# Ordering of the mask unpacking and the row clearing on the GpSimd queue ahead of the dilated attention

A Trainium2 kernel in raw Bass, reviewed for correctness before it was run.

## The reference

~~~python
import math
import jax, jax.numpy as jnp
from jax import lax
import numpy as np
D_MODEL = 1024
BATCH = 1
SEQ = 512
DEPTH = 1
D_MIX = D_MODEL
GLA_WIDTH = D_MIX // 2
GLA_HEADS = 4
GLA_DK = GLA_WIDTH // 2 // GLA_HEADS
GLA_DV = GLA_WIDTH // GLA_HEADS
GLA_RANK = 16
GLA_TAU = 16.0
GLA_CHUNK = 64
DSA_WIDTH = D_MIX - GLA_WIDTH
DSA_HEADS = 8
DSA_DH = DSA_WIDTH // DSA_HEADS
DSA_PATTERN = ((128, 1), (512, 4), (2048, 16))
DSA_BLOCK = 128
REL_BUCKETS = 32
REL_MAX_DIST = 2048
D_FF = 4 * D_MODEL
EPS = 1e-6
NEG = -1e30
IN_SPLITS = (
    GLA_HEADS * GLA_DK,
    GLA_HEADS * GLA_DK,
    GLA_WIDTH,
    GLA_WIDTH,
    GLA_RANK,
    DSA_WIDTH,
    DSA_WIDTH,
    DSA_WIDTH,
)
D_IN = sum(IN_SPLITS)
def rmsnorm(x, g):
    xf = x.astype(jnp.float32)
    y = xf * lax.rsqrt(jnp.mean(xf * xf, axis=-1, keepdims=True) + EPS)
    return (y * g.astype(jnp.float32)).astype(x.dtype)
def t5_bucket(dist):
    max_exact = REL_BUCKETS // 2
    n = np.maximum(dist, 0)
    large = max_exact + (np.log(np.maximum(n, 1) / max_exact)
                         / math.log(REL_MAX_DIST / max_exact)
                         * (REL_BUCKETS - max_exact)).astype(np.int32)
    large = np.minimum(large, REL_BUCKETS - 1)
    return np.where(n < max_exact, n, large).astype(np.int32)
def gla_mixer(q, k, v, glog):
    B, S, H, dk = q.shape
    dv = v.shape[-1]
    C = GLA_CHUNK
    n = S // C
    f32 = jnp.float32
    q = (q.astype(f32) * dk ** -0.5).reshape(B, n, C, H, dk)
    k = k.astype(f32).reshape(B, n, C, H, dk)
    v = v.astype(f32).reshape(B, n, C, H, dv)
    b = jnp.cumsum(glog.astype(f32).reshape(B, n, C, H, dk), axis=2)
    b_last = b[:, :, -1]
    q_dec = q * jnp.exp(b)
    k_inv = k * jnp.exp(-b)
    k_end = k * jnp.exp(b_last[:, :, None] - b)
    causal = jnp.tril(jnp.ones((C, C), dtype=bool))
    att = jnp.einsum('bnihk,bnjhk->bnhij', q_dec, k_inv)
    att = jnp.where(causal, att, 0.0)
    o_intra = jnp.einsum('bnhij,bnjhv->bnihv', att, v)
    inc = jnp.einsum('bnjhk,bnjhv->bnhkv', k_end, v)
    def step(state, inp):
        decay, upd = inp
        return decay[..., None] * state + upd, state
    _, s_prev = lax.scan(step, jnp.zeros((B, H, dk, dv), f32),
                         (jnp.exp(b_last).swapaxes(0, 1), inc.swapaxes(0, 1)))
    s_prev = s_prev.swapaxes(0, 1)
    o_inter = jnp.einsum('bnihk,bnhkv->bnihv', q_dec, s_prev)
    return (o_intra + o_inter).reshape(B, S, H, dv)
def dilated_branch(q, k, v, rel_bias, window, dilation):
    B, S, H, Dh = q.shape
    L = DSA_BLOCK
    span = window // dilation
    unit = dilation * L
    Sp = -(-S // unit) * unit
    n = Sp // dilation
    nb = n // L
    f32 = jnp.float32
    def to_sub(t):
        t = jnp.pad(t, ((0, 0), (0, Sp - S), (0, 0), (0, 0)))
        return t.reshape(B, n, dilation, H, Dh).transpose(0, 2, 3, 1, 4)
    def band(t):
        tb = jnp.pad(t, ((0, 0), (0, 0), (0, 0), (L, 0), (0, 0))).reshape(B, dilation, H, nb + 1, L, Dh)
        return jnp.concatenate([tb[:, :, :, :-1], tb[:, :, :, 1:]], axis=4)
    qb = to_sub(q).reshape(B, dilation, H, nb, L, Dh)
    kb = band(to_sub(k))
    vb = band(to_sub(v))
    steps = L + np.arange(L)[:, None] - np.arange(2 * L)[None, :]
    in_band = (steps >= 0) & (steps <= span)
    key_idx = np.arange(nb)[:, None, None] * L + np.arange(2 * L)[None, None, :] - L
    mask = jnp.asarray(in_band[None] & (key_idx >= 0))
    bias = jnp.transpose(rel_bias[t5_bucket(steps * dilation)], (2, 0, 1)).astype(f32)
    s = jnp.einsum('bdhcqe,bdhcke->bdhcqk', qb, kb).astype(f32) + bias[:, None]
    s = jnp.where(mask, s, NEG)
    m = jnp.max(s, axis=-1, keepdims=True)
    p = jnp.exp(s - m)
    den = jnp.sum(p, axis=-1, keepdims=True)
    o = jnp.einsum('bdhcqk,bdhcke->bdhcqe', p, vb.astype(f32)) / den
    lse = (m + jnp.log(den))[..., 0]
    o = o.reshape(B, dilation, H, n, Dh).transpose(0, 3, 1, 2, 4).reshape(B, Sp, H, Dh)[:, :S]
    lse = lse.reshape(B, dilation, H, n).transpose(0, 3, 1, 2).reshape(B, Sp, H)[:, :S]
    return o, lse
def dilated_mixer(q, k, v, rel_bias):
    q = q * DSA_DH ** -0.5
    outs, lses = [], []
    for window, dilation in DSA_PATTERN:
        o, lse = dilated_branch(q, k, v, rel_bias, window, dilation)
        outs.append(o)
        lses.append(lse)
    w = jax.nn.softmax(jnp.stack(lses, axis=0), axis=0)
    return jnp.sum(w[..., None] * jnp.stack(outs, axis=0), axis=0)
def first_inputs(seed: int = 0) -> dict:
    key = jax.random.key(seed)
    ks = jax.random.split(key, 16)
    f32 = jnp.float32
    nrm = lambda k, shape, scale: jax.random.normal(k, shape, f32) * scale
    return {
        "x": jax.random.normal(ks[0], (BATCH, SEQ, D_MODEL), f32),
        "attn_norm_g": 1.0 + nrm(ks[1], (DEPTH, D_MODEL), 0.02),
        "w_in": nrm(ks[2], (DEPTH, D_MODEL, D_IN), D_MODEL ** -0.5),
        "gla_gate_w2": nrm(ks[3], (DEPTH, GLA_RANK, GLA_HEADS * GLA_DK), GLA_RANK ** -0.5),
        "gla_gate_b": nrm(ks[4], (DEPTH, GLA_HEADS * GLA_DK), 0.1),
        "gla_norm_g": 1.0 + nrm(ks[5], (DEPTH, GLA_WIDTH), 0.02),
        "rel_bias": nrm(ks[6], (REL_BUCKETS, DSA_HEADS), 0.1),
        "w_out": nrm(ks[7], (DEPTH, D_MIX, D_MODEL), D_MIX ** -0.5),
        "mlp_norm_g": 1.0 + nrm(ks[8], (DEPTH, D_MODEL), 0.02),
        "w_ff1": nrm(ks[9], (DEPTH, D_MODEL, D_FF), D_MODEL ** -0.5),
        "w_ff2": nrm(ks[10], (DEPTH, D_FF, D_MODEL), D_FF ** -0.5),
        "final_norm_g": 1.0 + nrm(ks[11], (D_MODEL,), 0.02),
    }
def first_block(x, attn_norm_g, w_in, gla_gate_w2, gla_gate_b, gla_norm_g, rel_bias,
              w_out, mlp_norm_g, w_ff1, w_ff2, final_norm_g):
    B, S, _ = x.shape
    split_at = [int(i) for i in np.cumsum(IN_SPLITS)[:-1]]
    h = x
    for l in range(DEPTH):
        nx = rmsnorm(h, attn_norm_g[l])
        proj = jnp.einsum('bsd,dp->bsp', nx, w_in[l])
        gq, gk, gv, gr, glow, dq, dk_, dv_ = jnp.split(proj, split_at, axis=-1)
        gate_pre = (jnp.einsum('bsr,rk->bsk', glow, gla_gate_w2[l]) + gla_gate_b[l]).astype(jnp.float32)
        glog = jax.nn.log_sigmoid(gate_pre) / GLA_TAU
        o_a = gla_mixer(gq.reshape(B, S, GLA_HEADS, GLA_DK),
                        gk.reshape(B, S, GLA_HEADS, GLA_DK),
                        gv.reshape(B, S, GLA_HEADS, GLA_DV),
                        glog.reshape(B, S, GLA_HEADS, GLA_DK))
        o_a = o_a * lax.rsqrt(jnp.mean(o_a * o_a, axis=-1, keepdims=True) + EPS)
        o_a = o_a * gla_norm_g[l].astype(jnp.float32).reshape(GLA_HEADS, GLA_DV)
        o_a = o_a.reshape(B, S, GLA_WIDTH) * jax.nn.silu(gr.astype(jnp.float32))
        o_b = dilated_mixer(dq.reshape(B, S, DSA_HEADS, DSA_DH),
                            dk_.reshape(B, S, DSA_HEADS, DSA_DH),
                            dv_.reshape(B, S, DSA_HEADS, DSA_DH),
                            rel_bias).reshape(B, S, DSA_WIDTH)
        mixed = jnp.concatenate([o_a, o_b], axis=-1).astype(h.dtype)
        h = h + jnp.einsum('bsm,md->bsd', mixed, w_out[l])
        nm = rmsnorm(h, mlp_norm_g[l])
        a = jnp.square(jax.nn.relu(jnp.einsum('bsd,df->bsf', nm, w_ff1[l])))
        h = h + jnp.einsum('bsf,fd->bsd', a, w_ff2[l])
    return rmsnorm(h, final_norm_g)
SB_HEADS = 8
SB_HEAD_DIM = 64
SB_WIDTH = SB_HEADS * SB_HEAD_DIM
Q_BLOCK = 128
HG_HEADS = 4
HG_KEY_DIM = 128
HG_VAL_DIM = 128
HG_KEY_WIDTH = HG_HEADS * HG_KEY_DIM
HG_WIDTH = HG_HEADS * HG_VAL_DIM
HG_CHUNK = 64
MIX_WIDTH = SB_WIDTH + HG_WIDTH
FFN_HIDDEN = -(-8 * D_MODEL // (3 * 256)) * 256
IN_SIZES = (SB_WIDTH, SB_WIDTH, SB_WIDTH, HG_KEY_WIDTH, HG_KEY_WIDTH,
            HG_WIDTH, HG_WIDTH, D_MODEL, D_MODEL)
IN_WIDTH = sum(IN_SIZES)
def rms_norm(x, g):
    xf = x.astype(jnp.float32)
    y = xf * lax.rsqrt(jnp.mean(xf * xf, axis=-1, keepdims=True) + EPS)
    return (y * g.astype(jnp.float32)).astype(x.dtype)
def split_cols(t, sizes):
    idx, acc = [], 0
    for s in sizes[:-1]:
        acc += s
        idx.append(acc)
    return jnp.split(t, idx, axis=-1)
def stick_breaking_attention(q, k, v):
    seq = q.shape[2]
    scale = SB_HEAD_DIM ** -0.5
    outs = []
    for blk in range(seq // Q_BLOCK):
        t0 = blk * Q_BLOCK
        end = t0 + Q_BLOCK
        qb, kb, vb = q[:, :, t0:end], k[:, :, :end], v[:, :, :end]
        z = jnp.einsum('bhtd,bhsd->bhts', qb, kb).astype(jnp.float32) * scale
        t_idx = t0 + jnp.arange(Q_BLOCK)[:, None]
        s_idx = jnp.arange(end)[None, :]
        causal = s_idx < t_idx
        sp = jnp.where(causal, jax.nn.softplus(z), 0.0)
        rest = lax.cumsum(sp, axis=3, reverse=True) - sp
        w = jnp.where(causal, jnp.exp(jax.nn.log_sigmoid(z) - rest), 0.0)
        outs.append(jnp.einsum('bhts,bhsd->bhtd', w.astype(vb.dtype), vb))
    return jnp.concatenate(outs, axis=2)
def hgrn2_mixer(q_in, f_in, i_in, g_in, lb, norm_g):
    B, S, _ = q_in.shape
    n_chunks = S // HG_CHUNK
    f = lb + (1.0 - lb) * jax.nn.sigmoid(f_in.astype(jnp.float32))
    log_f = jnp.log(f)
    key = 1.0 - f
    q = jax.nn.silu(q_in.astype(jnp.float32))
    val = i_in.astype(jnp.float32)
    def to_chunks(t):
        return t.reshape(B, n_chunks, HG_CHUNK, HG_HEADS, -1).transpose(1, 0, 3, 2, 4)
    mask = jnp.tril(jnp.ones((HG_CHUNK, HG_CHUNK), dtype=bool))[:, :, None]
    def step(state, xs):
        qc, kc, vc, gc = xs
        b = jnp.cumsum(gc, axis=2)
        diff = b[:, :, :, None, :] - b[:, :, None, :, :]
        decay = jnp.exp(jnp.where(mask, diff, -jnp.inf))
        attn = jnp.einsum('bhtk,bhsk,bhtsk->bhts', qc, kc, decay)
        o_intra = jnp.einsum('bhts,bhsv->bhtv', attn, vc)
        o_inter = jnp.einsum('bhtk,bhkv->bhtv', qc * jnp.exp(b), state)
        b_last = b[:, :, -1:, :]
        new_state = jnp.exp(b_last[:, :, 0, :])[..., None] * state + \
            jnp.einsum('bhsk,bhsv->bhkv', kc * jnp.exp(b_last - b), vc)
        return new_state, o_intra + o_inter
    s0 = jnp.zeros((B, HG_HEADS, HG_KEY_DIM, HG_VAL_DIM), jnp.float32)
    _, o = lax.scan(step, s0, (to_chunks(q), to_chunks(key), to_chunks(val), to_chunks(log_f)))
    o = o.transpose(1, 0, 3, 2, 4).reshape(B, S, HG_HEADS, HG_VAL_DIM)
    o = rms_norm(o, norm_g)
    gate = jax.nn.silu(g_in.astype(jnp.float32)).reshape(B, S, HG_HEADS, HG_VAL_DIM)
    return (o * gate).reshape(B, S, HG_WIDTH).astype(q_in.dtype)
def hybrid_layer(x, norm1_g, w_in, q_norm_g, k_norm_g, lb, hg_norm_g, w_branch, w_out,
                 norm2_g, w_gate, w_up, w_down):
    B, S, _ = x.shape
    xn = rms_norm(x, norm1_g)
    proj = xn @ w_in
    q_sb, k_sb, v_sb, q_hg, f_hg, i_hg, g_hg, gate_sb, gate_hg = split_cols(proj, IN_SIZES)
    def heads(t):
        return t.reshape(B, S, SB_HEADS, SB_HEAD_DIM).transpose(0, 2, 1, 3)
    q = rms_norm(heads(q_sb), q_norm_g)
    k = rms_norm(heads(k_sb), k_norm_g)
    o_sb = stick_breaking_attention(q, k, heads(v_sb))
    o_sb = o_sb.transpose(0, 2, 1, 3).reshape(B, S, SB_WIDTH)
    o_hg = hgrn2_mixer(q_hg, f_hg, i_hg, g_hg, lb, hg_norm_g)
    y_sb = o_sb @ w_branch[:SB_WIDTH]
    y_hg = o_hg @ w_branch[SB_WIDTH:]
    mixed = jax.nn.sigmoid(gate_sb) * y_sb + jax.nn.sigmoid(gate_hg) * y_hg
    h = x + mixed @ w_out
    hn = rms_norm(h, norm2_g)
    ffn = (jax.nn.silu(hn @ w_gate) * (hn @ w_up)) @ w_down
    return h + ffn
def second_inputs(seed: int = 0) -> dict:
    key = jax.random.key(seed)
    ks = jax.random.split(key, 13)
    n = jax.random.normal
    f32 = jnp.float32
    return {
        "x": n(ks[0], (BATCH, SEQ, D_MODEL), f32),
        "norm1_g": 1.0 + 0.02 * n(ks[1], (DEPTH, D_MODEL), f32),
        "w_in": n(ks[2], (DEPTH, D_MODEL, IN_WIDTH), f32) * D_MODEL ** -0.5,
        "q_norm_g": 1.0 + 0.02 * n(ks[3], (DEPTH, SB_HEAD_DIM), f32),
        "k_norm_g": 1.0 + 0.02 * n(ks[4], (DEPTH, SB_HEAD_DIM), f32),
        "lb_table": 0.5 * n(ks[5], (DEPTH + 1, HG_KEY_WIDTH), f32),
        "hg_norm_g": 1.0 + 0.02 * n(ks[6], (DEPTH, HG_VAL_DIM), f32),
        "w_branch": n(ks[7], (DEPTH, MIX_WIDTH, D_MODEL), f32) * SB_WIDTH ** -0.5,
        "w_out": n(ks[8], (DEPTH, D_MODEL, D_MODEL), f32) * D_MODEL ** -0.5,
        "norm2_g": 1.0 + 0.02 * n(ks[9], (DEPTH, D_MODEL), f32),
        "w_ffn_gate": n(ks[10], (DEPTH, D_MODEL, FFN_HIDDEN), f32) * D_MODEL ** -0.5,
        "w_ffn_up": n(ks[11], (DEPTH, D_MODEL, FFN_HIDDEN), f32) * D_MODEL ** -0.5,
        "w_ffn_down": n(ks[12], (DEPTH, FFN_HIDDEN, D_MODEL), f32) * FFN_HIDDEN ** -0.5,
    }
def second_block(x, norm1_g, w_in, q_norm_g, k_norm_g, lb_table, hg_norm_g, w_branch, w_out,
              norm2_g, w_ffn_gate, w_ffn_up, w_ffn_down):
    lower_bounds = jnp.cumsum(jax.nn.softmax(lb_table.astype(jnp.float32), axis=0), axis=0)
    h = x
    for layer in range(DEPTH):
        h = hybrid_layer(h, norm1_g[layer], w_in[layer], q_norm_g[layer], k_norm_g[layer],
                         lower_bounds[layer], hg_norm_g[layer], w_branch[layer], w_out[layer],
                         norm2_g[layer], w_ffn_gate[layer], w_ffn_up[layer], w_ffn_down[layer])
    return h
def setup_inputs(seed=0):
    out = dict(first_inputs(seed))
    for name, value in second_inputs(seed + 1).items():
        if name != "x":
            out[name + "_2"] = value
    return out
def reference(
    x, attn_norm_g, w_in, gla_gate_w2, gla_gate_b, gla_norm_g, rel_bias, w_out, mlp_norm_g,
    w_ff1, w_ff2, final_norm_g, norm1_g_2, w_in_2, q_norm_g_2, k_norm_g_2, lb_table_2,
    hg_norm_g_2, w_branch_2, w_out_2, norm2_g_2, w_ffn_gate_2, w_ffn_up_2, w_ffn_down_2,
):
    x = first_block(
        x, attn_norm_g, w_in, gla_gate_w2, gla_gate_b, gla_norm_g, rel_bias, w_out, mlp_norm_g,
        w_ff1, w_ff2, final_norm_g,
    )
    return second_block(
        x, norm1_g_2, w_in_2, q_norm_g_2, k_norm_g_2, lb_table_2, hg_norm_g_2, w_branch_2,
        w_out_2, norm2_g_2, w_ffn_gate_2, w_ffn_up_2, w_ffn_down_2,
    )
_drawn_inputs = setup_inputs
def setup_inputs(seed=0):
    import zlib
    import numpy as np
    out = dict(_drawn_inputs(seed))
    spreads = {}
    factors = {'gla_norm_g': 5.605,
     'rel_bias': 4.231,
     'mlp_norm_g': 2.961,
     'norm1_g_2': 4.21,
     'q_norm_g_2': 28.356,
     'k_norm_g_2': 27.544,
     'lb_table_2': 3.498,
     'hg_norm_g_2': 8.0,
     'norm2_g_2': 13.297}
    for name, (base, spread) in spreads.items():
        noise = np.random.default_rng([zlib.crc32(name.encode()), seed]).standard_normal(out[name].shape)
        drawn = base * np.exp(spread * noise) if base else spread * noise
        out[name] = __import__('jax').numpy.asarray(drawn.astype(out[name].dtype))
    for name, factor in factors.items():
        out[name] = (out[name] * factor).astype(out[name].dtype)
    return out
~~~

## The kernel before

This version failed with a data race:

~~~text
RaceCondition: Single-core race (core 0)
WRITE(qD_77) without proper synchronization with prior op READ(cu_f_75) which is Pool instruction #10, but this WRITE is only synchronized with Pool instructions through #5.
Prior Instruction I-704 :  PL TensorCopy wait:S[masks_in]>=16 out=[dt.uint8@marks_50_set:[[896, 128], [1, 896]]] in=[dt.float32@cu_f_75_set:[[2816, 128], [1, 896]]] 
Current Instruction I-708 :  PL Memset wait:S[band_half]>=32 out=[dt.float32@qD_77_set:[[2048, 128], [1, 2048]]] mode=Const constant=0 
~~~

Parts that the change does not touch are left out, as marked.

~~~python
import math
from contextlib import ExitStack
import numpy as np
import concourse.bass as bass
from concourse import mybir
F32 = mybir.dt.float32
F32R = mybir.dt.float32r
U8 = mybir.dt.uint8
ALU = mybir.AluOpType
ACT = mybir.ActivationFunctionType
P = 128
S = 512
D = 1024
NT = S // P
EPS = 1e-6
NEG = -1e30
BIG = 3e38
FF1 = 4096
FF2 = 2816
UC = 256
PIECE = 1024
HL = 5
RAWS = 3
EARLY = 8
PAGE = 2048
DOWN = [(0, 8), (8, 16), (16, 22)]
SEVEN = [(0, S, 0, 0, "even"), (0, 0, UC, 2, "even_sum"), (1, 0, 5 * UC, 1, "odd"), (2, S, 2 * UC, 0, "odd_sum"),
         (2, 0, 6 * UC, 2, "odd"), (1, S, 4 * UC, 1, "odd_sum"), (3, 0, 3 * UC, 0, "odd_sum")]
SEVEN_GROUPS = 3
SEVENS = [("f2", 0), ("f2", 1), ("f2", 2), ("dn", 0), ("dn", 1), ("dn", 2)]
AHEAD = [("f1", 0), ("f1", 1), ("f1", 2), ("gu", 0), ("gu", 1), ("gu", 2)]
OPENS = (0, 1, 2, 5)
LAST = (0, 1, 2, 3, 4, 6, 5)
CLOSES = (4, 2, 5, 6)
PAIR_STEP = 3 * 0.12 / 0.681
PART = {"even": (0, UC), "even_sum": (UC, 2 * UC), "odd_sum": (2 * UC, 5 * UC), "odd": (5 * UC, 7 * UC)}
BAND = (S, P)
SHARED = {
# ... lines 39 to 45 left out
NAMED = {step: name for name, steps in SHARED.items() for step in steps}
# ... lines 47 to 79 left out
NATURAL = {"vG", "vD", "vS", "vH"}
SPARE = {("kG", 1), ("qS", 3), ("vS", 2)}
# ... lines 82 to 215 left out
def build_program(nc, A, out):
    with ExitStack() as ctx:
        plan = Plan()
        at, sems = {}, {}
        def new_sem(name):
            return ctx.enter_context(nc.semaphore(str(name)))
        pe, dve, act, pool, sp = (Lane(e, at, sems, new_sem) for e in (nc.tensor, nc.vector, nc.scalar, nc.gpsimd, nc.sync))
        top = [(nc.sbuf_base + 63) // 64 * 64]
        places = {}
# ... lines 225 to 245 left out
        WH = [sb(f"WH{i}", PIECE, F32R) for i in range(HL)]
        WL = [sb(f"WL{i}", PIECE, F32R) for i in range(HL)]
        RAW = [sb(f"RAW{i}", PIECE) for i in range(RAWS)]
        NH, NL = rows_of("NH", 8, F32R), rows_of("NL", 8, F32R)
# ... lines 250 to 275 left out
        AT = [sb(f"AT{i}", 1280) for i in range(2)]
# ... lines 277 to 281 left out
        band = nc.dram_tensor("band", (8, 2 * S), F32, kind="Internal")
# ... lines 283 to 323 left out
        ps = [ctx.enter_context(nc.psum_tensor(f"bank{i}", [P, S], F32))[:, :] for i in range(8)]
        GB, FB, OB = ps[0:3], ps[3:7], ps[7]
# ... lines 326 to 349 left out
        ADDED = 9
# ... lines 351 to 384 left out
        T_D = plan.start("qD")
# ... lines 386 to 388 left out
        ORDER = [(hp, rows) for hp in range(4) for rows in (((2, 0),), ((0, 0), (1, P)), ((3, 0),))]
        WIDTH = [sum((i + 1) * P for i, _ in rows) for hp, rows in ORDER]
        LONGEST, MIDDLE = NT * P, ((2, 0),)
        NA = len(ORDER)
        TASKS = [(h, n) for h in range(4) for n in range(8)]
# ... lines 394 to 442 left out
        T_DS = plan.start("qS") + 8
# ... lines 444 to 791 left out
        def scalar():
# ... lines 793 to 888 left out
            def gla(c):
# ... lines 890 to 916 left out
                for hh in range(2):
                    yield gla_time(c, 12 + hh) + 0.1
                    act.wait_ge(("gla_128", c, hh))
                    if c:
                        act.wait_ge(("gla_sum", hh))
                    act.wait_ge(("masks",))
                    b = bank_of("gla_128", c, hh)
                    e.activation(AT[hh][:, 512:640], b[:, 0:P], ACT.Copy)
# ... lines 925 to 1211 left out
        def vector():
# ... lines 1213 to 1329 left out
            def gla(c):
# ... lines 1331 to 1336 left out
                if c == 0:
                    yield gla_time(c, 0) - 0.05
                    dve.wait_ge(("masks",))
                    for i in range(2):
                        e.memset(AT[i][:, 0:S], 0.0).then_inc(*dve.sig("gla_zero", i))
                yield gla_time(c, 1)
                dve.wait_ge(("gla_a", c, 3))
                e.scalar_tensor_tensor(gp, gp, 0.0, ee, ALU.min, ALU.subtract).then_inc(*dve.sig("gla_log", c))
                dve.wait_ge(("gla_log", c), ("masks",))
                if c:
                    dve.wait_ge(("gla_a", 0, 5), ("gla_decay", 0, 64, 0), ("gla_decay", 0, 128, 0))
# ... lines 1348 to 1379 left out
                for hh in range(2):
                    a = AT[hh]
                    dve.wait_ge(("gla_diag", c, hh), ("masks",), ("gla_sum", hh) if c else ("gla_zero", hh))
                    e.copy_predicated(a[:, 0:S].rearrange("p (j t) -> p j t", j=NT),
                                      gla_mask.unsqueeze(1).to_broadcast([P, NT, P]),
# ... lines 1385 to 1430 left out
            def dilated():
                for s in range(NA + 3):
# ... lines 1433 to 1435 left out
                    if s >= 3:
                        heads_out("dil", s - 3, lambda hp: mixed[:, 4 + hp, :], [("band_stored",)])
                    if 1 <= s <= NA:
                        dve.wait_ge(("dil_e", s - 1))
# ... lines 1440 to 1655 left out
            def hgrn():
                def scan(h, c, dst, waits):
                    dve.wait_ge(("masks",), ("hf_log", h), *waits)
                    n = {64: 0, 128: 1, 256: 2}[c]
                    e.tensor_tensor_scan(dst, reset[n], hB[:, h, :], 0.0, ALU.mult, ALU.add).then_inc(*dve.sig("hg_scan", h, c))
# ... lines 1661 to 1737 left out
                def stores():
# ... lines 1739 to 1742 left out
                    for i, (h, n) in enumerate(TASKS):
                        yield h_time(i + 1, 1.5)
                        a, bank = ATh[h % 2], bank_of("hg_prod", i)
                        dve.wait_ge(("hg_prod", i), ("masks",))
                        if n:
                            dve.wait_ge(("hg_keep", i - 1))
# ... lines 1749 to 1764 left out
                        yield h_time(8 * h + 13, 1.75)
                        root_better(key, bank_of(*bank), hn[2], unit=8.0)
                        give(bank, ("dve_root", key, 1))
                        yield h_time(8 * h + 15, 1.7)
                        root_last(key, hn[1], hn[2])
                        dve.wait_ge(("dve_root", key, 3))
                        e.tensor_tensor(hn[1], OB, hn[1], ALU.mult).then_inc(*dve.sig("hg_normed", h))
                        ob["free"] = ("hg_normed", h)
                        yield h_time(8 * h + 16, 1.6)
                        dve.wait_ge(("hg_normed", h), ("gate", "hg", h))
                        e.tensor_tensor(mixed2[:, 4 + h, :], mixed2[:, 4 + h, :], hn[1], ALU.mult).then_inc(*dve.sig("hg_out", h))
                return [prepare(h) for h in range(4)] + [turned(), decays(), vals(), stores(), norms()]
            def gate_sigmoids():
                def one_(t):
                    u = t.i % 2
                    yield due(t)
                    dve.wait_ge(("product", "tile", t.g), ("scale", "second"))
                    if t.i >= 2:
                        dve.wait_ge(("sigmoid_v", ("gs", t.i - 2)))
                    else:
                        dve.wait_ge(*stick_end)
                    e.tensor_tensor(gx[u], bank_for(t), rs, ALU.mult).then_inc(*dve.sig("evac_v", t.g))
                    yield due(t, 6.0)
                    sigmoid_dve(("gs", t.i), gx[u], gate[t.i])
                return [one_(t) for t in plan.stage["gs"]]
            def branches():
                for t in plan.stage["br0"]:
                    yield t.v1 + 1.0
                    dve.wait_ge(("product", "tile", t.g), ("sigmoid", ("gs", t.i)))
                    e.tensor_tensor(gate[t.i], bank_for(t), gate[t.i], ALU.mult).then_inc(*dve.sig("evac_v", t.g))
                for t in plan.stage["br1"]:
                    yield t.v1 + 1.0
                    n = 8 + t.i
                    dve.wait_ge(("product", "tile", t.g), ("sigmoid", ("gs", n)))
                    e.tensor_tensor(gate[n], bank_for(t), gate[n], ALU.mult).then_inc(*dve.sig("evac_v", t.g))
                    dve.wait_ge(("evac_v", t.g))
                    e.tensor_tensor(gate[t.i], gate[t.i], gate[n], ALU.add).then_inc(*dve.sig("mixed_gl", t.i))
                    yield t.v1 + 1.4
                    dve.wait_ge(hi("gated", t.i), hi("mixed2", 7), ("mixed_gl", t.i))
                    e.tensor_tensor(ml[:, t.i, :], gate[t.i], mh[:, t.i, :].bitcast(F32),
                                    ALU.subtract).then_inc(*dve.sig(*lo("gated", t.i)))
            def swiglu(g):
                def gate(t):
                    u = 2 * ((t.i // 2) % 3)
                    x, e_ = ft2[u], ft2[u + 1]
                    yield due(t)
                    dve.wait_ge(("product", "tile", t.g), ("scale", "ffn"))
                    if t.i >= 6 or g:
                        g0, k0 = (g, t.i // 2 - 3) if t.i >= 6 else (g - 1, t.i // 2 + 5)
                        dve.wait_ge(*(("pair_low", 3 + g0, k0 // 2, part) for part in PART))
                    e.tensor_tensor(x, bank_for(t), rs, ALU.mult).then_inc(*dve.sig("evac_v", t.g))
                    yield due(t, 5.0)
                    sigmoid_dve((("gu", g), t.i), x, e_)
                    dve.wait_ge(("sigmoid_v", (("gu", g), t.i)))
                    e.tensor_tensor(x, x, rs, ALU.mult).then_inc(*dve.sig("swi_a", g, t.i))
                    yield due(t, 9.0)
                    dve.wait_ge(("sigmoid", (("gu", g), t.i)), ("swi_a", g, t.i))
                    e.tensor_tensor(x, x, e_, ALU.mult).then_inc(*dve.sig("swi_b", g, t.i))
                def up(t):
                    k = (t.i // 2) % 8
                    x = ft2[2 * ((t.i // 2) % 3)]
                    yield up_time(t, 0.0)
                    dve.wait_ge(("product", "tile", t.g), ("swi_b", g, t.i - 1))
                    e.tensor_tensor(x, bank_for(t), x, ALU.mult).then_inc(*dve.sig("evac_v", t.g))
                    j = k // 2
                    T1, T2, T3, T4 = (sums2[:, i * UC:(i + 1) * UC] for i in range(4))
                    def rest(part, x):
                        lo_, hi_ = PART[part]
                        dve.wait_ge(("pair_high", 3 + g, j, part))
                        e.tensor_tensor(AL1[j][:, lo_:hi_], x, AH1[j][:, lo_:hi_].bitcast(F32),
                                        ALU.subtract).then_inc(*dve.sig("pair_low", 3 + g, j, part))
                    def difference(n, to, a, b, *waits):
                        dve.wait_ge(*waits)
                        e.tensor_tensor(to, a, b, ALU.subtract).then_inc(*dve.sig("pair_sum", 3 + g, j, n))
                    if k % 2 == 0:
                        yield up_time(t, 0.6)
                        back = [("pair_low", 3 + g, j - 1, "odd_sum") if j else ("pair_low", 2 + g, 3, "odd_sum")]
                        difference(0, T1, x[:, UC:], x[:, 0:UC], ("evac_v", t.g), *back)
                        yield up_time(t, 1.2)
                        rest("even", x[:, 0:UC])
                        yield up_time(t, 3.5)
                        rest("even_sum", T1)
                    else:
                        x1 = ft2[2 * ((k - 1) % 3)]
                        yield up_time(t, 0.6)
                        difference(1, T2, x[:, UC:], T1, ("evac_v", t.g), ("pair_sum", 3 + g, j, 0))
                        difference(2, T3, x[:, UC:], x1[:, UC:])
                        difference(3, T4, x[:, 0:UC], T2, ("pair_sum", 3 + g, j, 1))
                        yield up_time(t, 1.2)
                        rest("odd", x)
                        yield up_time(t, 3.5)
                        rest("odd_sum", sums2[:, UC:4 * UC])
                return [up(t) if t.i % 2 else gate(t) for t in plan.stage["gu", g]]
            streams = [prologue(), early_low(), sums("attn"), root("attn", mean_time["attn"]), bands(), low_rank()]
            streams += [put("qG", qG, 0.125), put("kG", kG)]
            streams += silu_gate("gG", lambda i: mixed[:, i, :], lambda i: g_gla[:, i:i + 1], gt_, [])
            streams += [gla(0), gla(1), put("qD", qD, -0.125, [("rows_cleared", "dil")]), put("kD", kD)]
            streams += [mixed_split("mixed", k, T_A1 - 2.0 + 0.2 * k, []) for k in range(4)]
            streams += [dilated(), to_h("wo0", "wo0", lambda k: x_in(k)[-1])]
            streams += [mixed_split("mixed", k, dil_done(k - 4), []) for k in range(4, 8)]
            streams += [to_h("wo1", "mlp", lambda k: ("h", "wo0", k)), sums("mlp")]
            streams += [operand_row("mlp", "n_mlp", k, square_time("mlp", k), g_mlp, [("h", "mlp", k)]) for k in range(4)]
            streams += [operand_row("mlp", "n_mlp", k, plan.start(("f1", 0)) + 1.0 + 0.1 * k, g_mlp, [("h", "mlp", k)])
                        for k in range(4, 8)]
            streams += [root("mlp", mean_time["mlp"]), gain_product()]
            for g in range(4):
                streams += relu2(g)
                if g < SEVEN_GROUPS:
                    streams += [*quarter_rests(g), seven_out(g)]
                else:
                    streams += [to_h(("f2", g), "second", lambda k, b=g - 1: ("h", ("f2", b), k))]
            streams += [sums("second")]
            streams += [operand_row("second", "n_second", k, square_time("second", k), g_fn, [("h", "second", k)]) for k in range(8)]
            streams += [root_second(), lower_bound(), *qk_norm("qS", qS, 0), *qk_norm("kS", kS, 1), stick()]
            streams += silu_gate("hq", lambda i: hq[:, i, :], lambda i: one, hs, [("one",)])
            streams += hg_f()
            streams += silu_gate("hg", lambda i: mixed2[:, 4 + i, :], lambda i: g_hg, hs, [])
            streams += [*hgrn(), *gate_sigmoids()]
            streams += [mixed_split("mixed2", k, mixed2_done(k), []) for k in range(8)]
            streams += [branches(), to_h("wo2", "ffn", lambda k: ("h", "x2", k)), sums("ffn")]
            streams += [operand_row("ffn", "n_ffn", k, square_time("ffn", k), g_n2, [("h", "ffn", k)]) for k in range(8)]
            streams += [root("ffn", mean_time["ffn"])]
            for g in range(3):
                streams += swiglu(g)
                streams += [*quarter_rests(3 + g), seven_out(3 + g)]
            yield from merge(*streams)
        toep_of = [0, 1, 1, 2, 2, 3, 3, 3]
        scale_of = {"n_attn": "attn", "n_mlp": "mlp", "n_second": "second", "n_ffn": "ffn"}
        def gpsimd():
            e = pool.e
            def lows():
                for p, (u, k, m) in enumerate(plan.pieces):
                    if p in firsts or plan.step(p) is not None:
                        continue
                    yield low_time(p)
                    st, name, i, kt, cols, k0 = plan.units[u]
                    n = m * cols
                    src = A[name] if i is None else A[name][i]
                    pool.wait_ge(("high_negated", p))
                    e.dma_start(WL[p % HL][:, 0:n], src[:, k * cols:(k + m) * cols],
                                accum_op=ALU.add).then_inc(*pool.sig(f"low_added{p % HL}", p, by=16))
            def quarter_sums(u):
                p, s = plan.first[u], plan.sevens.index(u) % 2
                c = plan.quarter(u)
                A12, A22, S1, A11, A21 = (quarters[s][:, i * c:(i + 1) * c] for i in range(5))
                S4, S2 = quarters_s[:, 0:c], quarters_s[:, c:2 * c]
                def add(key, to, a, b, op, *waits):
                    pool.wait_ge(*waits)
                    e.tensor_tensor(to, a, b, op).then_inc(*pool.sig("quarter_sum", u, key))
                n = plan.sevens.index(u)
                g, f1 = n // 4, plan.stage[AHEAD[n // 4]]
                if g < 3:
                    early = {0: (0, 0, 0.5, 1.5, 2.5), 1: (3.5, 4.5, 6, 6.5, 7)} if g == 0 else {0: (0, 0.5, 1, 2, 2.5), 1: (3, 4, 6, 6.5, 7)}
                    moments = early.get(n % 4)
                else:
                    moments = ({0: (2, 2, 4, 4, 6), 1: (8, 8, 14, 14, 15)} if g < 5 else
                               {0: (0, 0, 2, 2, 4), 1: (6, 6, 10, 10, 11)}).get(n % 4)
                def moment(i):
                    if n % 4 > 1:
                        return seven_back(p) + (-0.24, 0.8, 2.37, 3.41, 4.45)[i] * plan.seventh(u)
                    return due(f1[int(moments[i])], (8.0 if g > 2 and (n % 4, i) == (1, 4) else 0.9) + 7.6 * (moments[i] % 1))
                def ahead(i):
                    if n % 4 < 2:
                        m = int(moments[i])
                        pool.wait_ge(("product", "tile", f1[m].g) if m == moments[i] else
                                     ("pair_low", g, m // 2, "odd_sum" if m % 2 else "even_sum"))
                yield moment(0)
                ahead(0)
                add("S1", S1, A22, A21, ALU.add, (f"quarters_2{s}", u), (f"quarters_1{s}", u))
                yield moment(1)
                ahead(1)
                add("S3", A21, A11, A21, ALU.subtract, ("quarter_sum", u, "S1"))
                yield moment(2)
                ahead(2)
                back = [("low_sum", plan.first[plan.sevens[n - 1]] + 2)] if n else []
                add("A12 + A11", S4, A12, A11, ALU.add, *back)
                yield moment(3)
                ahead(3)
                add("S4", S4, S4, S1, ALU.subtract, ("quarter_sum", u, "A12 + A11"))
                yield moment(4)
                ahead(4)
                add("S2", S2, S1, A11, ALU.subtract)
            def zeros():
                yield -60.0
                e.memset(rs, 0.0).then_inc(*pool.sig("zeros"))
            def highs():
                for p in sorted(loaded):
                    yield split_time(p)
                    u, k, m = plan.pieces[p]
                    st, name, i, kt, cols, k0 = plan.units[u]
                    u0, k0, m0 = plan.pieces[p - HL]
                    pool.wait_ge(("product", "block", u0, k0 + m0 - 1))
                    e.dma_start(WH[p % HL][:, 0:m * cols], A[name][i][:, k * cols:(k + m) * cols]).then_inc(
                        *pool.sig(f"high_loaded{p % HL}", p, by=16))
            def masks():
                yield 50.0
                pool.wait_ge(("masks_in",))
                e.tensor_copy(marks, cu_f[:, 0:7 * P])
                e.tensor_copy(diag_mask, cu_f[:, 7 * P:9 * P])
                e.tensor_copy(resets, cu_f[:, 9 * P:]).then_inc(*pool.sig("masks"))
                pool.wait_ge(("band_stored",))
                e.memset(qD, 0.0)
                e.memset(mixed[:, 4:8, :], 0.0).then_inc(*pool.sig("rows_cleared", "dil"))
            def cleared():
                yield plan.start("qS") + 3.0
                pool.wait_ge(("product", "tile", plan.stage["f2", 3][-1].g))
                for i in range(4):
                    yield plan.start("qS") + 3.0 + i
                    e.memset(qS[:, i, :], 0.0)
                    o = e.memset(mixed2[:, i, :], 0.0)
                o.then_inc(*pool.sig("rows_cleared", "stick"))
            yield from merge(zeros(), highs(), lows(), masks(), cleared(), *(quarter_sums(u) for u in plan.sevens))
        def sync():
            e = sp.e
            def weights():
                last = {}
                for p, (u, k, m) in enumerate(plan.pieces):
                    if p in loaded:
                        continue
                    if plan.step(p) is not None:
                        continue
                    r = raw_slot[p]
                    q = last.get(r)
                    last[r] = p
                    yield -29.0 + 2 * p if q is None else max(low_time(q) + 1.8 if q in after else split_time(q) + 0.1, split_time(p) - 20.0)
                    st, name, i, kt, cols, k0 = plan.units[u]
                    src = A[name] if i is None else A[name][i]
                    if q is not None:
                        sp.wait_ge(low(q) if q in firsts else ("high", q))
                    if st == "br0":
                        sp.wait_ge(("turn", 3))
                    e.dma_start(RAW[r][:, 0:m * cols], src[:, k * cols:(k + m) * cols]).then_inc(*sp.sig(f"raw{r}", p, by=16))
            def quarter_weights():
                for s, u in enumerate(plan.sevens):
                    if s in (0, 1, 12, 13):
                        yield plan.start(AHEAD[s // 4]) + 2.0 + 4.0 * (s % 2)
                        sp.wait_ge(*((("h", "wo0", 7), ("dil_out", 3)) if s < 2 else [("product", "tile", plan.stage["wo2"][-1].g)]))
                    else:
                        p = plan.first[plan.sevens[s - 2]]
                        yield low_time(p + 3) + 1.2
                        sp.wait_ge(*(("low_sum", p + i) for i in (0, 1, 3)), ("quarter_sum", plan.sevens[s - 2], "S2"))
                    src, q = A[plan.units[u][1]][plan.units[u][2]], quarters[s % 2]
                    c = plan.quarter(u)
                    e.dma_start(q[:, 0:2 * c], src[:, 0:2 * c]).then_inc(*sp.sig(f"quarters_2{s % 2}", u, by=16))
                    e.dma_start(q[:, 3 * c:5 * c], src[:, 2 * c:4 * c]).then_inc(*sp.sig(f"quarters_1{s % 2}", u, by=16))
            def inputs():
                for i in (3, 5, 7):
                    yield -27.0 + i
                    e.dma_start(hT[:, i, :], x_src[:, i, :]).then_inc(*sp.sig(f"x{i}", by=16))
                yield -12.0
                e.dma_start(rel, A["rel_aug"]).then_inc(*sp.sig("rel", by=16))
                e.dma_start(gw2, A["gate_w2"]).then_inc(*sp.sig("gate_w2", by=16))
                for i, n in enumerate(BAND):
                    e.dma_start(onehot[i][:, 0:n], A["onehot"][:, i * S:i * S + n]).then_inc(*sp.sig(f"onehot{i}", by=16))
                for half, n in enumerate(BAND):
                    yield 24.8 + half
                    sp.wait_ge(("band_rows", half))
                    e.dma_start(band.ap()[:, half * S:half * S + n], rows[half][:, 0:n]).then_inc(*sp.sig("band_half", half, by=16))
                at["band_stored",] = at["band_half", 1]
                yield 30.0
                e.dma_start(cu_f, A["c_masks"]).then_inc(*sp.sig("masks_in", by=16))
            def toeplitz():
                for i, (h0, h1) in enumerate([(0, 1), (1, 3), (3, 5), (5, 8)]):
                    yield gla_time(1, 12.5) if i < 2 else T_A1 - 0.9
                    sp.wait_ge(("band_stored",))
                    if i < 2:
                        sp.wait_ge(("gla_keep", 1, 0, 64), ("gla_keep", 1, 1, 64), ("gla_64", 1, 1), ("gla_diag", 1, 1))
                    else:
                        sp.wait_ge(("gla_end",))
                    src = bass.AP(tensor=band.ap().tensor, offset=2 * S * h0, ap=[[1, P], [2 * S, h1 - h0], [1, S]])
                    e.dma_start(toep[:, h0:h1, :], src).then_inc(*sp.sig(f"toep{i}", by=16))
            def outputs():
                for t in plan.stage["dn", 2]:
                    yield t.v1 + 1.1
                    if t.i < 7:
                        sp.wait_ge(("h", ("dn", 2), t.i))
                        e.dma_start(out[t.i], hT[:, t.i, :]).then_inc(*sp.sig("out", t.i, by=16))
                    else:
                        u = plan.sevens[-1]
                        sp.wait_ge(("h_part", u, 6))
                        e.dma_start(out[7][:, UC:], hT[:, 7, UC:]).then_inc(*sp.sig("out", 7, by=16))
                        sp.wait_ge(("h_part", u, 5))
                        e.dma_start(out[7][:, 0:UC], hT[:, 7, 0:UC]).then_inc(*sp.sig("out", 8, by=16))
                yield plan.end + 100
                sp.wait_ge(("out", 8))
            yield from merge(weights(), quarter_weights(), inputs(), toeplitz(), outputs())
        for _ in merge(tensor(), scalar(), vector(), gpsimd(), sync()):
            pass
def t5_bucket(dist):
    half = 16
    n = np.maximum(dist, 0)
    large = half + (np.log(np.maximum(n, 1) / half) / math.log(2048 / half) * (32 - half)).astype(np.int32)
    return np.where(n < half, n, np.minimum(large, 31)).astype(np.int32)
def constants():
    i = np.arange(P)
    f = np.zeros((P, 4 * P + S), np.float32)
    f[:, 0:P] = np.eye(P)
    f[:, P:2 * P] = 1.0 / 1024
    f[:, 2 * P:3 * P] = np.eye(P)[::-1]
    f[:, 3 * P:4 * P] = (i[:, None] // 64 == i[None, :] // 64) / 64.0
    f[:, 4 * P:] = BIG
    f[:, 4 * P + 3 * P:] = np.where(i[None, :] < i[:, None], BIG, NEG)
    u = np.zeros((P, 10 * P + 3 * S), np.float32)
    s, t = i[:, None], i[None, :]
    for n in range(7):
        m = 1 << n
        level = (s // (2 * m) == t // (2 * m)) & (s % (2 * m) < m)
        later = np.flatnonzero(i % (2 * m) >= m)
        u[:, n * P:n * P + 64] = level[:, later]
        u[:, n * P + 64:(n + 1) * P] = level[::-1, later]
    u[:, 7 * P:8 * P] = s == t
    u[:, 8 * P:9 * P] = s[::-1] == t
    u[:, 9 * P:10 * P] = (s // 64 == t // 64) & (s <= t)
    for n, c in enumerate((64, 128, 256)):
        u[:, 10 * P + n * S:10 * P + (n + 1) * S] = (np.arange(S) % c != 0)[None, :]
    d = np.arange(2 * S) - (P - 1)
    count = (d >= 0) * ((d <= 128).astype(int) + (d % 4 == 0) + (d % 16 == 0))
    oh = np.zeros((33, 2 * S), np.float32)
    oh[t5_bucket(d), np.arange(2 * S)] = d >= 0
    oh[32] = np.where(count > 0, np.log(np.maximum(count, 1)), NEG)
    return f, u, oh
def lay_out(x):
    def cols(v, n):
        return np.asarray(v).reshape(n, P).T
    def cut(w, kt, c):
        K, N = w.shape
        v = w.reshape(K // (kt * P), kt, P, N // c, c).transpose(0, 3, 2, 1, 4)
        return np.ascontiguousarray(v.reshape(-1, P, kt * c))
    f, u, oh = constants()
    a = {"c_f32": f, "c_masks": u, "onehot": oh}
    w_in = x["w_in"][0]
    x_t = x["x"][0].T.reshape(8, P, S).transpose(1, 0, 2).reshape(P, 8 * S)
    a["w_in"] = cut(np.concatenate([w_in[:, 0:512], w_in[:, 768:1536], w_in[:, 1552:3088]], 1), 8, UC)
    a["w_vg"] = cut(np.concatenate([w_in[:, 512:768], w_in[:, 1536:1552]], 1), 8, UC + 16)[0]
    wo = x["w_out"][0]
    a["w_out"] = cut(wo, 4, 512)
    a["w_ff1"] = cut(x["w_ff1"][0], 8, UC)
    def quartered(v):
        n = v.shape[-1] // UC
        v = v.reshape(-1, P, n // 2, 2, 2, P).transpose(0, 1, 3, 4, 2, 5)
        return np.ascontiguousarray(v[:, :, ::-1]).reshape(-1, P, n * UC)
    a["w_ff2"] = quartered(cut(x["w_ff2"][0], 8, UC)[:4 * SEVEN_GROUPS])
    a["w_ff2_last"] = cut(x["w_ff2"][0], 8, UC)[4 * SEVEN_GROUPS:]
    a["w_in_2"] = cut(x["w_in_2"][0], 8, UC)
    a["w_vs"] = cut(np.ascontiguousarray(x["w_in_2"][0][:, 1024:1536]), 8, 512)[0]
    a["w_branch"] = cut(x["w_branch_2"][0], 4, 512)
    a["w_out_2"] = cut(x["w_out_2"][0], 8, UC)
    gt, up, dn = x["w_ffn_gate_2"][0], x["w_ffn_up_2"][0], x["w_ffn_down_2"][0]
    gu = np.stack([gt.reshape(D, FF2 // P, P), up.reshape(D, FF2 // P, P)], 2).reshape(D, 2 * FF2)
    a["w_gu"] = cut(gu, 8, UC)
    for n, (b, e) in enumerate([(0, 8), (8, 16), (16, 22)]):
        a[f"w_down{n}"] = cut(dn[b * P:e * P], e - b, UC)
        if ("dn", n) in SEVENS:
            a[f"w_down{n}"] = quartered(a[f"w_down{n}"])
    qk = np.stack([np.concatenate([x["q_norm_g_2"][0]] * 2), np.concatenate([x["k_norm_g_2"][0]] * 2)], 1)
    gains = np.concatenate([
        cols(x["attn_norm_g"][0], 8), cols(x["mlp_norm_g"][0], 8), cols(x["final_norm_g"], 8), cols(x["norm1_g_2"][0], 8),
        cols(x["norm2_g_2"][0], 8), cols(x["gla_norm_g"][0], 4), cols(x["gla_gate_b"][0], 2), qk,
        x["hg_norm_g_2"][0][:, None], cols(x["lb_table_2"][0], 4), cols(x["lb_table_2"][1], 4)], 1)
    a["xT"] = np.ascontiguousarray(np.concatenate([gains, np.zeros((P, 64 - gains.shape[1]), np.float32), x_t], 1))
    a["gate_w2"] = np.ascontiguousarray(x["gla_gate_w2"][0])
    a["rel_aug"] = np.concatenate([x["rel_bias"], np.ones((1, 8), np.float32)])
    return a
def kernel(**inputs):
    import concourse.bacc as _bacc
    from concourse.bass_utils import run_bass_kernel_spmd as _run
    arrays = lay_out({k: np.asarray(v) for k, v in inputs.items()})
    nc = _bacc.Bacc("TRN2", target_bir_lowering=False, num_devices=1)
    A = {n: nc.dram_tensor("in_" + n, v.shape, mybir.dt.from_np(v.dtype), kind="ExternalInput").ap() for n, v in arrays.items()}
    out = nc.dram_tensor("out_0", (8, P, S), F32, kind="ExternalOutput").ap()
    build_program(nc, A, out)
    r = _run(nc, [{"in_" + n: v for n, v in arrays.items()}], core_ids=[0])
    y = np.asarray(r.results[0]["out_0"]).reshape(D, S)
    return np.ascontiguousarray(y.T).reshape(1, S, D)
~~~

## The change

The packed masks arrive in the staging tensor `cu_f`, and GpSimd unpacks them into `marks`, `diag_mask` and `resets`. The staging bytes are then reused by `qD`, which GpSimd clears together with the upper half of `mixed`, so that the dilated attention starts from zeroed rows. The clear now waits for the completion of the last unpacking copy as well as for the band stores.

~~~diff
--- before.py
+++ after.py
@@ -1961,9 +1961,9 @@
                 pool.wait_ge(("masks_in",))
                 e.tensor_copy(marks, cu_f[:, 0:7 * P])
                 e.tensor_copy(diag_mask, cu_f[:, 7 * P:9 * P])
                 e.tensor_copy(resets, cu_f[:, 9 * P:]).then_inc(*pool.sig("masks"))
-                pool.wait_ge(("band_stored",))
+                pool.wait_ge(("masks",), ("band_stored",))
                 e.memset(qD, 0.0)
                 e.memset(mixed[:, 4:8, :], 0.0).then_inc(*pool.sig("rows_cleared", "dil"))
             def cleared():
                 yield plan.start("qS") + 3.0
~~~

## The check

The check is the build for the chip, then a run in the instruction-level simulator with its race detector on. The run must end, and the outputs must be finite and agree with the reference within bounds. The ways it can end:

A. it passes
B. a data race: two accesses to the same memory (SBUF, PSUM or DRAM) that nothing orders, a PSUM bank conflict among them
C. a semaphore race: a wait that different increments can meet, or an increment or clear that is not ordered with a wait and can change what the wait sees
D. deadlock or hang: instructions wait on each other for ever, whether the build finds the cycle, the simulator stops, or the run times out
E. NaN or inf turns up in an output or on the way
F. wrong values: finite, but they differ from the reference by more than the check allows
G. a read of memory that was never written or still holds another tile's data, or an access out of bounds
H. the build refuses the kernel: no space, an operand or instruction that the hardware rules do not allow, or a check of the builder such as low-precision accumulation
I. the chip stops the program with an error

## The review, before the run

**Reported hazard.** `cu_f` is 2816 fp32 columns, `qD` is 2048, and they share bytes. GpSimd reads `cu_f` in three copies and then runs `e.memset(qD, 0.0)`. The old wait was only `band_half >= 32`, which covers Pool work through #5, while the marks copy is #10. Program order does not close this gap. The Trainium skill's page "GPSIMD Engine Reference" says that a Pool instruction may start on one core while other cores still work on the previous one.

**New edge.** `pool.wait_ge(("masks",), ("band_stored",))` waits on the signal attached to the third copy, `e.tensor_copy(resets, cu_f[:, 9 * P:]).then_inc(*pool.sig("masks"))`. The detector counts synchronisation as a prefix of Pool instructions ("through #5"). Completion of copy three, about #12, therefore also covers #10 and #11. The three slices 0:896, 896:1152 and 1152:2816 are all the reads of `cu_f` in the text shown.

**Second memset.** `e.memset(mixed[:, 4:8, :], 0.0)` follows on the same queue and inherits both waits. Its signal `rows_cleared` is what `put("qD", qD, -0.125, [("rows_cleared", "dil")])` waits for, so the DVE writes of `qD` come after the clear.

**Write before the copies.** The DMA into `cu_f` signals `masks_in` by 16, and Pool waits for it before the first copy. This is safe. The failing run had already executed that DMA and the copies, so the write of `cu_f` against earlier tenants of its bytes had passed the detector.

**Deadlock.** Pool waits on its own signal, but the increment is on an instruction already ahead in the queue and needs only `masks_in`. Self-waits are normal in this file: `add("S3", ..., ("quarter_sum", u, "S1"))` does the same. `band_stored` was already waited for here, so no new cross-engine edge appears and no cycle can form.

**Semaphore counts.** `masks` is incremented once and never cleared in the code shown. `band_stored` aliases `("band_half", 1)`: two DMAs of 16 make the 32 seen in the tool message, and only the full count meets it. `pool.sig("masks")` runs before the new wait is built, so the key exists. Waits with two keys already occur on Pool, as in the `S1` step.

**Other tenants of the `cu_f` bytes.** ACT waits for `("masks",)` before writing `AT[hh][:, 512:640]`, although that copy needs no mask. DVE waits for it before `e.memset(AT[i][:, 0:S], 0.0)`. If `AT` overlaps the staging area too, both are guarded. `put("kD", kD)` has no explicit wait. If it follows the `qD` put or the GLA mask waits on the DVE queue, which the merge times suggest, it inherits the order.

**Numerics.** The mask values are 0 or 1, so the conversion to uint8 in `marks` is exact. The change alters no arithmetic, shape or access pattern. The zeros still land before the `qD` rows are written.

**Least trusted place.** The allocation lines that place `cu_f`, `qD` and the GLA scratch are not shown. The earlier run stopped at its first race, early in the schedule. A second tenant of the `cu_f` or `qD` bytes could have been hidden: an ACT write in an early `gla_a` step before ACT's `masks` wait, or an older reader of `qD` or `mixed[:, 4:8, :]` that `band_stored` does not cover. `heads_out("dil", ..., [("band_stored",)])` repeats the same wait for the upper `mixed` rows, which suggests that the band rows are the old tenant there and are covered. Nothing shown contradicts the layout, but it cannot be fully closed.

Chances: A 0.65, B 0.23, C 0.02, D 0.02, E 0.01, F 0.04, G 0.01, H 0.01, I 0.01.

Forecast: A

## The result

The version passed the check. It also gave the right result on a Trainium2 chip.

## Why

**What the earlier failure fixes.** The report names two Pool instructions. I-704 is the copy into `marks`, which reads columns 0:896 of `cu_f`. I-708 is `e.memset(qD, 0.0)`, which writes bytes that overlap them. I-708 carried only `wait:S[band_half]>=32`, and the detector called it synchronised "through #5", while I-704 is #10. The detector did not accept queue order on one engine as an ordering.

**The edge that closes it.** `pool.wait_ge(("masks",), ("band_stored",))` stands before the memset. The `masks` increment is attached to the last of three copies, `e.tensor_copy(resets, cu_f[:, 9 * P:]).then_inc(*pool.sig("masks"))`. No `yield` lies between the copies, so they are consecutive on Pool. If #10 is the first, the others are #11 and #12.

The copies read columns 0:896, 896:1152 and 1152:2816, which is all of `cu_f`. The passing run shows that the detector takes completion of the last copy as covering the first.

**Slips that could have left a race (not run).**
- With the signal on the copy to `marks`, the wait would cover #10 only, and two reads of `cu_f` would stay unordered with the memset.
- A second wait on `masks_in` would order the memset after the DMA into `cu_f`. I-704 already had that wait, so it would add nothing.
- Replacing `band_stored` instead of adding to it would drop the wait for the band DMAs; whether both keys are needed is not settled. `heads_out("dil", ...)` passes the same key for the upper rows of `mixed`, which suggests that the key protects an older use of those bytes.

**No hang.** On the Pool queue the three copies come first, then the wait, then the two memsets. The `masks` increment sits ahead of the wait, on a copy that needs only `masks_in`. Placed before the `resets` copy, the same wait would have made Pool wait for its own later increment, if the build accepted it (not run).

**Counts.** `at["band_stored",] = at["band_half", 1]` stands for the second of two DMAs that each add 16, so 32 is the full count. That is the value in the tool message.

**The readers after the clear.** `rows_cleared` is signalled by `e.memset(mixed[:, 4:8, :], 0.0)`, the second of the two memsets. `put("qD", qD, -0.125, [("rows_cleared", "dil")])` is given it as a wait for the DVE writes of `qD`; the body of `put` is not shown. With that wait the zeros land before the data.

**Numerics.** The change adds only a wait. The masks that `constants()` builds are 0 or 1, so the conversion to uint8 in `marks` loses nothing.

**What stays open.** The overlap of `qD` and `cu_f` is proved by the report, but its offsets are not. The run shows that no further race was found, but not which wait protects each other tenant of those bytes. No run removed `band_stored`, so whether both keys are needed is not settled.

## On a chip

This version also gave the right result on a Trainium2 chip, so for this kernel the question is answered as far as that run goes. A simulator pass alone leaves open how engine timing falls on silicon; the Trainium skill's "GPSIMD Engine Reference" says that the eight Q7 cores are not held together between consecutive Pool instructions. Whether the old version would have gone wrong on a chip rests on nothing shown.

## The review in hindsight

The forecast was right. The deciding step was "Completion of copy three, about #12, therefore also covers #10 and #11", together with the check that the three slices are all the reads of `cu_f` in the text shown. The deadlock step also holds: the increment is ahead of the wait in the same queue.

One reason was looser than it reads. The review explained the hazard by Q7 cores running apart from each other. The skill page warns of a Pool instruction that reads partitions which a different core wrote in the one before. Here a copy reads and a memset writes, and both are plain per-partition work, in which core k serves the same 16 partitions each time. The firm ground for the wait was the detector's own report, which the review also quoted.

The order of `put("kD", kD)` was inferred from "which the merge times suggest" and not from a wait. The run found no race there, but it does not show that this inference is the reason.

## What to carry to other kernels

When a staging tensor's bytes are reused, make the first new write wait for the completion of every read of the old data, even when both run on the same engine. Check that on each engine that reads it the awaited signal covers the last of the readers, that a DMA that reads it is covered by a wait too, and that no other reader or writer of those bytes is left out. When a wait on an engine's own signal is added, check that the increment is ahead of it in that queue, and keep the waits that were already there.
